# A change to a kernel

A Trainium2 kernel in Tile. Each change is traced through the code before it is run; then its result is given, and at the end why.

## The inputs

From the reference program:

~~~python
D_MODEL = 1024
BATCH = 1
SEQ = 2048
DEPTH = 1
DEC_BATCH = 8
DEC_SEQ = 4
PAST_LEN = 16384
PAGE_SIZE = 128
MIX_WIDTH = D_MODEL
DN_WIDTH = MIX_WIDTH // 2
DN_HEADS = 4
DN_HEAD_DIM = DN_WIDTH // DN_HEADS
GLA_WIDTH = MIX_WIDTH - DN_WIDTH
GLA_HEADS = 4
GLA_HEAD_DIM = GLA_WIDTH // GLA_HEADS
GLA_GATE_RANK = 16
GLA_GATE_NORM = 16.0
CONV_WIDTH = 4
DN_CHUNK = 64
GLA_CHUNK = 16
D_FF = 4 * D_MODEL
EPS = 1e-6
IN_SIZES = (3 * DN_WIDTH, DN_WIDTH, DN_HEADS, DN_HEADS, GLA_WIDTH, GLA_WIDTH, GLA_WIDTH, GLA_WIDTH, GLA_GATE_RANK)
IN_COLS = 3 * DN_WIDTH + DN_WIDTH + 2 * DN_HEADS + 4 * GLA_WIDTH + GLA_GATE_RANK
kernel_name = "hymba_gdn_gla_adaln_step"
_drawn_inputs = setup_inputs
def setup_inputs(seed: int = 0) -> dict:
    key = jax.random.key(seed)
    ks = jax.random.split(key, 24)
    nrm = jax.random.normal
    dt = jnp.exp(jax.random.uniform(ks[10], (DEPTH, DN_HEADS)) * (math.log(0.1) - math.log(0.001)) + math.log(0.001))
    return {
        "x_prompt": nrm(ks[0], (BATCH, SEQ, D_MODEL), jnp.float32),
        "x_sample": nrm(ks[1], (DEC_BATCH, DEC_SEQ, D_MODEL), jnp.float32),
        "state_dn_conv": nrm(ks[2], (DEPTH, DEC_BATCH, CONV_WIDTH - 1, 3 * DN_WIDTH), jnp.float32),
        "state_dn": 0.5 * nrm(ks[3], (DEPTH, DEC_BATCH, DN_HEADS, DN_HEAD_DIM, DN_HEAD_DIM), jnp.float32),
        "state_gla": 0.5 * nrm(ks[4], (DEPTH, DEC_BATCH, GLA_HEADS, GLA_HEAD_DIM, GLA_HEAD_DIM), jnp.float32),
        "c_prompt": nrm(ks[5], (BATCH, D_MODEL), jnp.float32),
        "c_sample": nrm(ks[6], (DEC_BATCH, D_MODEL), jnp.float32),
        "w_ada": 0.5 * D_MODEL ** -0.5 * nrm(ks[7], (DEPTH, D_MODEL, 6 * D_MODEL), jnp.float32),
        "b_ada": 0.01 * nrm(ks[8], (DEPTH, 6 * D_MODEL), jnp.float32),
        "w_norm1": 1.0 + 0.02 * nrm(ks[9], (DEPTH, D_MODEL), jnp.float32),
        "w_in": D_MODEL ** -0.5 * nrm(ks[11], (DEPTH, D_MODEL, IN_COLS), jnp.float32),
        "w_conv": CONV_WIDTH ** -0.5 * nrm(ks[12], (DEPTH, CONV_WIDTH, 3 * DN_WIDTH), jnp.float32),
        "dn_a_log": jnp.log(jax.random.uniform(ks[13], (DEPTH, DN_HEADS), jnp.float32, 1.0, 16.0)),
        "dn_dt_bias": dt + jnp.log(-jnp.expm1(-dt)),
        "w_dn_norm": 1.0 + 0.02 * nrm(ks[14], (DEPTH, DN_HEAD_DIM), jnp.float32),
        "w_gla_g2": GLA_GATE_RANK ** -0.5 * nrm(ks[15], (DEPTH, GLA_GATE_RANK, GLA_WIDTH), jnp.float32),
        "b_gla_g": 0.1 * nrm(ks[16], (DEPTH, GLA_WIDTH), jnp.float32),
        "w_gla_norm": 1.0 + 0.02 * nrm(ks[17], (DEPTH, GLA_HEAD_DIM), jnp.float32),
        "w_o": MIX_WIDTH ** -0.5 * nrm(ks[18], (DEPTH, MIX_WIDTH, D_MODEL), jnp.float32),
        "w_norm2": 1.0 + 0.02 * nrm(ks[19], (DEPTH, D_MODEL), jnp.float32),
        "w_up": D_MODEL ** -0.5 * nrm(ks[20], (DEPTH, D_MODEL, D_FF), jnp.float32),
        "w_down": D_FF ** -0.5 * nrm(ks[21], (DEPTH, D_FF, D_MODEL), jnp.float32),
        "w_norm_f": 1.0 + 0.02 * nrm(ks[22], (D_MODEL,), jnp.float32),
    }
def setup_inputs(seed=0):
    import zlib
    import numpy as np
    out = dict(_drawn_inputs(seed))
    spreads = {}
    factors = {'w_dn_norm': 8.0, 'w_gla_norm': 8.0, 'w_norm2': 6.025, 'w_norm_f': 2.813}
    for name, (base, spread) in spreads.items():
        noise = np.random.default_rng([zlib.crc32(name.encode()), seed]).standard_normal(out[name].shape)
        drawn = base * np.exp(spread * noise) if base else spread * noise
        out[name] = __import__('jax').numpy.asarray(drawn.astype(out[name].dtype))
    for name, factor in factors.items():
        out[name] = (out[name] * factor).astype(out[name].dtype)
    return out
~~~

## The kernel

This version passes the check below. Parts that the changes do not touch are left out, as marked.

~~~python
from contextlib import ExitStack
import numpy as np
import concourse.bass as bass
import concourse.tile as tile
from concourse import mybir
from concourse._compat import with_exitstack
F32 = mybir.dt.float32
F32R = mybir.dt.float32r
BF16 = mybir.dt.bfloat16
I32 = mybir.dt.int32
AF = mybir.ActivationFunctionType
ALU = mybir.AluOpType
ADD, SUB, MUL, MAX, MIN = ALU.add, ALU.subtract, ALU.mult, ALU.max, ALU.min
P = 128
D = 1024
NG = 4
# ... lines 17 to 19 left out
OFF = [32, 0, 0, 0]
# ... lines 21 to 24 left out
def _consts():
    i = np.arange(P)
    f = {}
    f["ident"] = np.eye(P)
# ... lines 29 to 54 left out
    def pack(d, at):
        o = 0
        for k, v in d.items():
            at[k] = (o, v.shape[1])
            o += v.shape[1]
# ... lines 60 to 63 left out
def tile_trunk(ctx: ExitStack, tc: tile.TileContext, a: dict):
    nc = tc.nc
    V, S, G, T, Y = nc.vector, nc.scalar, nc.gpsimd, nc.tensor, nc.sync
# ... lines 67 to 69 left out
    pp = ctx.enter_context(tc.tile_pool(name="pp", bufs=1, space=bass.MemoryType.PSUM))
    def gps():
        return pp.tile([P, 512], F32, name="gps", bufs=2)
    def mps():
        return pp.tile([P, 512], F32, name="mps", bufs=3)
    def cps():
        return pp.tile([P, 512], F32, name="cps", bufs=3)
    hp = ctx.enter_context(tc.tile_pool(name="hp", bufs=4))
    stage = ctx.enter_context(ExitStack())
    mp = stage.enter_context(tc.tile_pool(name="mp", bufs=1))
    sp = stage.enter_context(tc.tile_pool(name="sp", bufs=2))
    S.preload_act_table_set("natural_log_exp_and_others")
    cf = const.tile([P, CF.shape[1]], F32, name="cf")
    Y.dma_start(out=cf, in_=a["cf"])
    cb = const.tile([P, CB.shape[1]], BF16, name="cb")
# ... lines 85 to 91 left out
    ident, ones, triu = c32("ident"), c32("ones"), c32("triu")
# ... lines 93 to 96 left out
    def load(name, shape):
        t = const.tile(shape, F32, name=name)
        Y.dma_start(out=t, in_=a[name])
        return t
    cT = sp.tile([P, 512], F32, name="on", bufs=1)[:, 0:256].rearrange("p (k c) -> p k c", k=8)
    Y.dma_start(out=cT, in_=a["cT"])
# ... lines 103 to 106 left out
    whn = load("w_hn", [P, 2])
    bg = load("b_gla", [P, 4])
    cst = load("st_conv", [P, 12, 8, 3])
    def sigm(x):
        V.tensor_scalar(out=x, in0=x, scalar1=1e18, scalar2=None, op0=MIN)
        S.activation(out=x, in_=x, func=AF.Ln, bias=1.0)
        S.activation(out=x, in_=x, func=AF.Exp, scale=-1.0)
    cs = const.tile([P, 8, 32], F32, name="cs")
    S.activation(out=cs, in_=cT, func=AF.Exp, scale=-1.0)
# ... lines 116 to 118 left out
    def ada(cb, wt):
        ps = cps()
        for hf in range(2):
            w = wt[hf]
            Y.dma_start(out=w, in_=a["w_ada"][hf * 512:hf * 512 + 512, cb * 512:cb * 512 + 512].rearrange("(k p) c -> p k c", p=P))
# ... lines 124 to 127 left out
        pt = cps()
        for j in range(4):
            T.matmul(pt[:, 32 * j:32 * j + 32], lhsT=ms[:, j * P:(j + 1) * P], rhs=c32("id32"), start=True, stop=True)
        V.tensor_tensor(out=modT[:, 4 * cb:4 * cb + 4, :], in0=pt[:, 0:128].rearrange("p (j r) -> p j r", j=4)[:, :, 0:9],
                        in1=bada[:, 4 * cb:4 * cb + 4].unsqueeze(2).broadcast_to([P, 4, 9]), op=ADD)
    def mid_tiles():
        return [mp.tile([P, 4, 512], F32, name=t) for t in ("vt", "Um")]
# ... lines 135 to 137 left out
    def split(src, n=1024, nk=8):
        raw = wp.tile([P, 1088], F32, name="raw")
        Y.dma_start(out=raw[:, 0:n], in_=src)
        hi = wp.tile([P, 1088], F32R, name="wh")[:, 0:n]
        lo = wp.tile([P, 1088], F32R, name="wl")[:, 0:n]
        S.copy(out=hi, in_=raw[:, 0:n])
# ... lines 144 to 151 left out
    def proj(g, blk, h):
        w = split(a["w_in"][blk])
        out = []
        for c0, c1 in BLK[g]:
            ps = gps()
            prod(ps[:, 0:c1 - c0], w, (lambda k: h[0][:, k, c0:c1], lambda k: h[1][:, k, c0:c1]), range(8), range(8))
            out.append((ps[:, 0:c1 - c0], c0, c1))
        return out
    def sq_add(acc, k, x, eng=V):
        n = acc.shape[-1]
# ... lines 162 to 167 left out
    def sq_end(g, acc):
        tg = TG[g]
        rb = sp.tile([P, 544], F32, name="cv")
        for c0, c1 in BLK[g]:
            ps = mps()[:, 0:c1 - c0]
# ... lines 173 to 175 left out
        S.activation(out=r, in_=v, func=AF.Ln)
        S.activation(out=r, in_=r, func=AF.Exp, scale=-0.5)
# ... lines 178 to 183 left out
    def prep_h(g):
        off, tg = OFF[g], TG[g]
        hi = hp.tile([P, 8, 544], F32R, name="hb")
        lo = hp.tile([P, 8, 544], F32R, name="hb")
        wt = None
        xq = mid_tiles()
        for q in range(2):
            Y.dma_start(out=xq[q], in_=a["xT0"][:, 4 * q:4 * q + 4, 32:544] if g == 0 else a["xT"][g - 1, :, 4 * q:4 * q + 4, :])
        acc = sp.tile([P, 544], F32, name="cv")
        if g == 0:
            xs = sp.tile([P, 512], F32, name="t2", bufs=3)[:, 0:256].rearrange("p (k t) -> p k t", k=8)
            Y.dma_start(out=xs, in_=a["xT0"][:, :, 0:32])
# ... lines 196 to 202 left out
        if g == 0:
            wt = [hp.tile([P, 8, 544], F32, name="hb").rearrange("p k t -> p (k t)") for _ in range(2)]
# ... lines 205 to 230 left out
    def ts_tiles(g):
        v = mp.tile([P, 4, 256], F32, name="v", bufs=2)
        sm = sp.tile([P, 4, 16], F32, name="gsm")
        vs = sms = None
        if g == 0:
            vs = sp.tile([32, 256], F32, name="vs")
            sms = sp.tile([32, 16], F32, name="gsms")
        return v, sm, vs, sms
    def proj_ts(g, which, h, dst, q):
        nsm = 8 if which == 0 else 16
        nco = 256 + nsm
        v, sm, vs, sms = dst
        wh, wl = split(a["w_ts%d" % which][q], 4 * nco, 4)
        for n in ([-1] if g == 0 else []) + list(range(4)):
            ps = gps()[:, 0:nco]
            c0 = 0 if n < 0 else OFF[g] + n * P
            for kk in range(4):
                for i, (hh, w) in enumerate(((0, wh), (0, wl), (1, wh))):
                    T.matmul(ps, lhsT=h[hh][:, 4 * q + kk, c0:c0 + P], rhs=w[:, kk, :],
                             start=(kk == 0 and i == 0), stop=(kk == 3 and i == 2))
            vd, sd = (vs, sms[:, 0:nsm]) if n < 0 else (v[:, n, :], sm[:, n, 0:nsm])
            pv, pd = (ps[0:32, 0:256], ps[0:32, 256:nco]) if n < 0 else (ps[:, 0:256], ps[:, 256:nco])
            if q == 0:
                S.copy(out=vd, in_=pv)
                V.tensor_copy(out=sd, in_=pd)
# ... lines 256 to 261 stand in the diff
    def gate(g, ct, h, blk):
        for ps, c0, c1 in proj(g, blk, h):
            e = sp.tile([P, 512], F32, name="e", bufs=3)[:, 0:c1 - c0]
            S.activation(out=e, in_=ps, func=AF.Exp, scale=-1.0)
            sigm(e)
            V.tensor_tensor(out=e, in0=ps, in1=e, op=MUL)
            Y.dma_start(out=zscr[ct, :, GC[g] + c0:GC[g] + c1], in_=e)
    def head_out(pso, r, sc, dst, dn, alloc=None):
# ... lines 270 to 281 stand in the diff
            S.activation(out=j[0:r], in_=src[:, n, :], func=AF.Square, accum_out=acc[:, n:n + 1])
    def rsq(dst, src, mul, add, r):
        n = src.shape[-1]
        t = sp.tile([P, 8], F32, name="rsqt")
        V.tensor_scalar(out=t[0:r, 0:n], in0=src, scalar1=mul, scalar2=add, op0=MUL, op1=ADD)
        G.tensor_tensor(out=dst, in0=t[0:r, 0:n], in1=mhalf[0:r, 0:n], op=ALU.pow)
    Sg = [None] * 4
    Sd = [None] * 4
    g2s = const.tile([P, 512], F32R, name="g2s")
    wg2 = sp.tile([P, 512], F32, name="oc", bufs=1)[0:16]
    Y.dma_start(out=wg2, in_=a["w_g2"])
# ... lines 293 to 298 left out
    def gate_rank(g, sm, sms):
        off = OFF[g]
        todo = [(sm, 4, P, off)] + ([(sms, 1, 32, 0)] if g == 0 else [])
        for src, nt, r, c in todo:
            ps = mps()
            for n in range(nt):
                T.transpose(out=ps[0:16, n * r:(n + 1) * r], in_=src[:, n, :] if nt == 4 else src, identity=ident[0:r, 0:r])
            w = nt * r
            S.copy(out=ggT[0:16, c:c + w], in_=ps[0:16, 0:w])
            S.copy(out=ggT[64:80, c:c + w], in_=ps[0:16, 0:w])
            V.tensor_tensor(out=ggT[32:48, c:c + w], in0=ps[0:16, 0:w], in1=ggT[0:16, c:c + w].bitcast(F32), op=SUB)
    B3 = "p (b s) -> p b s"
    N4 = "p (n s) -> p n s"
    def gla_pre(g, hd):
        off, tg = OFF[g], TG[g]
        B = sp.tile([P, 544], F32, name="gB", bufs=1)
        for c0, c1 in BLK[g]:
            ps = mps()[:, 0:c1 - c0]
            T.matmul(ps, lhsT=g2s[:, hd * P:(hd + 1) * P], rhs=ggT[:, c0:c1], start=True, stop=True)
            e = sp.tile([P, 512], F32, name="e", bufs=3)[:, 0:c1 - c0]
            S.activation(out=e, in_=ps, func=AF.Abs, bias=bg[:, hd:hd + 1])
            S.activation(out=e, in_=e, func=AF.Exp, scale=-1.0)
            S.activation(out=e, in_=e, func=AF.Ln, bias=1.0)
            V.tensor_scalar(out=B[:, c0:c1], in0=ps, scalar1=bg[:, hd:hd + 1], scalar2=0.0, op0=ADD, op1=MIN)
            G.tensor_tensor(out=B[:, c0:c1], in0=B[:, c0:c1], in1=e, op=SUB)
        V.tensor_tensor_scan(out=B[:, 0:tg], data0=cbf("reset")[:, 32 - off:32 - off + tg], data1=B[:, 0:tg],
                             initial=0.0, op0=MUL, op1=ADD)
        Bp = B[:, off:tg]
        Bb = Bp.rearrange(B3, s=32)
        Bm = Bb[:, :, 15]
        Bl = Bp.rearrange(N4, s=P)[:, :, 127]
        arg = sp.tile([P, 512], F32, name="e", bufs=3)
        V.tensor_tensor(out=arg.rearrange(B3, s=32), in0=Bb, in1=Bm.unsqueeze(2).broadcast_to([P, 16, 32]), op=SUB)
        Kd = sp.tile([P, 512], F32, name="gK")
        S.activation(out=Kd, in_=arg, func=AF.Exp, scale=-1.0 / 16)
        Qm = sp.tile([P, 512], F32, name="gQ")
        S.activation(out=Qm, in_=arg, func=AF.Exp, scale=1.0 / 16)
        ex = sp.tile([P, 4, 6], F32, name="ex")
        el = sp.tile([P, 16], F32, name="el")
        eq = sp.tile([P, 16], F32, name="eq")
        eb = sp.tile([P, 4], F32, name="eb")
        Bm4 = Bm.rearrange("p (n i) -> p n i", i=4)
        o = 0
        for I in range(1, 4):
            V.tensor_tensor(out=ex[:, :, o:o + I], in0=Bm4[:, :, I:I + 1].broadcast_to([P, 4, I]), in1=Bm4[:, :, 0:I], op=SUB)
            o += I
        V.tensor_tensor(out=el.rearrange("p (n i) -> p n i", i=4), in0=Bl.unsqueeze(2).broadcast_to([P, 4, 4]), in1=Bm4, op=SUB)
        S.activation(out=ex, in_=ex, func=AF.Exp, scale=1.0 / 16)
        S.activation(out=el, in_=el, func=AF.Exp, scale=1.0 / 16)
        S.activation(out=eq, in_=Bm, func=AF.Exp, scale=1.0 / 16)
        S.activation(out=eb, in_=Bl, func=AF.Exp, scale=1.0 / 16)
        kqs = None
        if g == 0:
# ... lines 352 to 373 stand in the diff
        lq = mp.tile([P, 2, 512], F32, name="NL", bufs=2)
        kl, qd = lq[:, 0], lq[:, 1]
        V.tensor_tensor(out=kl.rearrange(B3, s=32), in0=Kd.rearrange(B3, s=32),
                        in1=el.unsqueeze(2).broadcast_to([P, 16, 32]), op=MUL)
        V.tensor_tensor(out=qd.rearrange(B3, s=32), in0=Qm.rearrange(B3, s=32),
                        in1=eq.unsqueeze(2).broadcast_to([P, 16, 32]), op=MUL)
        ko = sp.tile([P, 4, 6, 32], F32, name="ko", bufs=1)
        K4 = Kd.rearrange("p (n j s) -> p n j s", j=4, s=32)
        o = 0
        for I in range(1, 4):
# ... lines 384 to 386 left out
        K3 = Kd.rearrange(N4, s=P)
        Q3 = Qm.rearrange(N4, s=P)
        ps = mps()
        for n in range(4):
            T.transpose(out=ps[:, n * P:(n + 1) * P], in_=kl[:, n * P:(n + 1) * P], identity=ident)
        kd = sp.tile([P, 4, P], F32, name="gkd", bufs=1)
        S.copy(out=kd, in_=ps.rearrange(N4, s=P))
        at = sp.tile([P, 4, P], F32, name="gat", bufs=1)
        G.memset(at, 0.0)
        pa = mps().rearrange(N4, s=P)
        for I in range(4):
# ... lines 398 to 402 left out
        for I in range(1, 4):
# ... lines 404 to 407 left out
        for I in range(4):
            i0, i1 = 32 * I, 32 * I + 32
            V.copy_predicated(out=at[0:i1, :, i0:i1], mask=tmask[0:i1, i0:i1].unsqueeze(1).broadcast_to([i1, 4, 32]),
                              data=pa[0:i1, :, i0:i1])
        po = mps().rearrange(N4, s=P)
        hh = hd % 2
        for n in range(4):
            vv = v[:, n, hh * P:(hh + 1) * P]
            St = Sg[hd]
            if St is not None:
                T.matmul(po[:, n, :], lhsT=qd[:, n * P:(n + 1) * P], rhs=St, start=True, stop=False)
            T.matmul(po[:, n, :], lhsT=at[:, n, :], rhs=vv, start=(St is None), stop=True)
            pS = mps()[:, 0:P]
# ... lines 421 to 431 left out
        if g == 0:
            tasks.append(lambda: gla_sample(hd, kqs, kqs[:, 2], vs[:, hh * P:(hh + 1) * P]))
        if g == NG - 1:
            Y.dma_start(out=a["o_gla_p"][hd], in_=Sg[hd])
    def sample_tile(hd):
        t = mp.tile([P, 16, P], F32, name=("vt", "Um")[hd % 2])
        return t[:, 0:8], t[0:32, 8:16]
    def state_update(hd, S0, km, kd, u, dec, out_ap):
# ... lines 440 to 442 left out
        for q in range(2):
            ps = cps().rearrange(N4, s=P)
# ... lines 445 to 447 left out
        Y.dma_start(out=out_ap, in_=S0)
    def gla_sample(hd, kqs, Bs, vv):
        b4 = "p (b s) -> p b s"
        qs = sp.tile([P, 32], F32, name="qs", bufs=1)
        ks = sp.tile([P, 32], F32, name="ks", bufs=1)
        S.activation(out=qs, in_=Bs, func=AF.Exp, scale=1.0 / 16)
        S.activation(out=ks, in_=Bs, func=AF.Exp, scale=-1.0 / 16)
        V.scalar_tensor_tensor(out=qs, in0=qs, scalar=SCALE, in1=kqs[:, 1], op0=MUL, op1=MUL)
        V.tensor_tensor(out=ks, in0=ks, in1=kqs[:, 0], op=MUL)
        db = sp.tile([P, 8], F32, name="dbs", bufs=1)
        kl = sp.tile([P, 32], F32, name="kls", bufs=1)
        B4 = Bs.rearrange(b4, s=4)
        V.tensor_tensor(out=kl.rearrange(b4, s=4), in0=B4[:, :, 3:4].broadcast_to([P, 8, 4]), in1=B4, op=SUB)
        S.activation(out=kl, in_=kl, func=AF.Exp, scale=1.0 / 16)
        V.tensor_tensor(out=kl, in0=kl, in1=kqs[:, 0], op=MUL)
        S.activation(out=db, in_=B4[:, :, 3], func=AF.Exp, scale=1.0 / 16)
        S0, km = sample_tile(hd)
        Y.dma_start(out=S0, in_=a["st_gla"][:, hd])
        ps = cps()
# ... lines 467 to 470 left out
        ps = cps()
        T.matmul(ps[0:32, 0:32], lhsT=ks, rhs=qs, start=True, stop=True)
        T.transpose(out=ps[0:32, P:2 * P], in_=kl, identity=ident)
        at = sp.tile([32, 32], F32, name="ats", bufs=1)
        V.tensor_tensor(out=at, in0=ps[0:32, 0:32], in1=c32("tri_s")[0:32], op=MUL)
# ... lines 476 to 478 left out
        T.matmul(po, lhsT=at, rhs=vv, start=True, stop=False)
        T.matmul(po, lhsT=oi, rhs=ident, start=False, stop=True)
# ... lines 481 to 487 left out
    S.activation(out=negA, in_=dnp[:, 0:4], func=AF.Exp)
# ... lines 489 to 492 left out
    def dn_gates(src, r, nt, gd, be):
        x = sp.tile([P, 4, 4], F32, name="gx")[0:r, :, 0:nt]
        e = sp.tile([P, 4, 4], F32, name="ge")[0:r, :, 0:nt]
        av = src[:, :, 0:4].rearrange("p n h -> p h n")
        bv = src[:, :, 4:8].rearrange("p n h -> p h n")
        V.tensor_tensor(out=x, in0=av, in1=dnp[0:r, 4:8].unsqueeze(2).broadcast_to([r, 4, nt]), op=ADD)
        S.activation(out=e, in_=x, func=AF.Abs)
        S.activation(out=e, in_=e, func=AF.Exp, scale=-1.0)
        S.activation(out=e, in_=e, func=AF.Ln, bias=1.0)
        V.scalar_tensor_tensor(out=e, in0=x, scalar=0.0, in1=e, op0=MAX, op1=ADD)
        V.tensor_tensor(out=gd, in0=e, in1=negA[0:r].unsqueeze(2).broadcast_to([r, 4, nt]), op=MUL)
# ... lines 504 to 511 stand in the diff
        g2 = gd.rearrange("p h n -> p (h n)")
        ps = mps()
        T.matmul(ps[:, 0:16], lhsT=triu, rhs=g2, start=True, stop=True)
        pl = mps()
        T.matmul(pl[:, 0:16], lhsT=ones, rhs=g2, start=True, stop=True)
        pr_ = mps()
        T.matmul(pr_[0:16, 0:P], lhsT=g2, rhs=triu, start=True, stop=True)
        eG = sp.tile([P, 16], F32, name="eG")
# ... lines 520 to 522 left out
        S.activation(out=eG, in_=ps[:, 0:16], func=AF.Exp)
        S.activation(out=eL, in_=pl[:, 0:16], func=AF.Exp)
        V.tensor_copy(out=Gc, in_=ps[:, 0:16])
        V.tensor_tensor(out=kc, in0=pl[:, 0:16], in1=Gc, op=SUB)
        S.activation(out=kc, in_=kc, func=AF.Exp)
# ... lines 528 to 536 left out
        if g == 0:
            gs = sp.tile([32, 4], F32, name="gs", bufs=1)
            bs = sp.tile([32, 4], F32, name="bs", bufs=1)
            dn_gates(sms.unsqueeze(1), 32, 1, gs.unsqueeze(2), bs.unsqueeze(2))
            ps = mps()
# ... lines 542 to 546 left out
            pl = mps()
# ... lines 548 to 557 left out
            pb = mps()
# ... lines 559 to 562 left out
            eGb = sp.tile([P, 4, 32], F32, name="eGbs", bufs=1)
            S.activation(out=eGb, in_=pb[:, 0:128].rearrange("p (h t) -> p h t", h=4), func=AF.Exp)
            Da = sp.tile([32, 4, 32], F32, name="Das", bufs=1)
            Db = sp.tile([32, 4, 32], F32, name="Dbs", bufs=1)
            for hd in range(4):
                for dst, mk in ((Da, "mas"), (Db, "mbs")):
                    V.scalar_tensor_tensor(out=dst[:, hd], in0=pb[0:32, hd * 32:hd * 32 + 32], scalar=Gs[:, hd:hd + 1],
                                           in1=c32(mk)[0:32], op0=SUB, op1=ADD)
            S.activation(out=Da, in_=Da, func=AF.Exp)
# ... lines 572 to 578 stand in the diff
        off, tg = OFF[g], TG[g]
        raw = sp.tile([P, 515], F32, name="craw", bufs=1)
        xs = None
        for ps, c0, c1 in blocks:
            if c0 < off:
                xs = sp.tile([P, 8, 7], F32, name="xs")
                S.copy(out=xs[:, :, 3:7], in_=ps[:, 0:32].rearrange("p (b t) -> p b t", t=4))
                S.copy(out=raw[:, 3:3 + c1 - off], in_=ps[:, off:c1])
            else:
                S.copy(out=raw[:, 3 + c0 - off:3 + c1 - off], in_=ps)
        if g == 0:
            G.memset(raw[:, 0:3], 0.0)
        else:
            G.tensor_copy(out=raw[:, 0:3], in_=halo[0][:, ct, :])
        G.tensor_copy(out=halo[1][:, ct, :], in_=raw[:, 512:515])
        cp = dst[:, off:tg]
        V.tensor_scalar(out=cp, in0=raw[:, 0:512], scalar1=wconv[:, ct, 0:1], scalar2=None, op0=MUL)
        for i in range(1, 4):
            V.scalar_tensor_tensor(out=cp, in0=raw[:, i:i + 512], scalar=wconv[:, ct, i:i + 1], in1=cp, op0=MUL, op1=ADD)
        if g == 0:
            V.tensor_copy(out=xs[:, :, 0:3], in_=cst[:, ct])
            V.tensor_copy(out=cso[:, ct], in_=xs[:, :, 4:7])
            c4 = dst[:, 0:32].rearrange("p (b t) -> p b t", t=4)
            V.tensor_scalar(out=c4, in0=xs[:, :, 0:4], scalar1=wconv[:, ct, 0:1], scalar2=None, op0=MUL)
            for i in range(1, 4):
                V.scalar_tensor_tensor(out=c4, in0=xs[:, :, i:i + 4], scalar=wconv[:, ct, i:i + 1], in1=c4, op0=MUL, op1=ADD)
        e = sp.tile([P, 544], F32, name="ce", bufs=1)
        S.activation(out=e[:, 0:tg], in_=dst[:, 0:tg], func=AF.Exp, scale=-1.0)
        sigm(e[:, 0:tg])
        V.tensor_tensor(out=dst[:, 0:tg], in0=dst[:, 0:tg], in1=e[:, 0:tg], op=MUL)
    def bc4(x, hd, n=P):
        return x[:, hd * 4:hd * 4 + 4].unsqueeze(2).broadcast_to([P, 4, n])
    def decay_mat(hd, gm, mk):
        ps = mps()
        T.matmul(ps, lhsT=onesb[0:96], rhs=gm[0:96], start=True, stop=False)
        T.matmul(ps, lhsT=G3n[0:96], rhs=sel[0:96, hd].unsqueeze(2).broadcast_to([96, 4, P]), start=False, stop=False)
        T.matmul(ps, lhsT=identb, rhs=cbf(mk).unsqueeze(1).broadcast_to([P, 4, P]), start=False, stop=True)
        e = sp.tile([P, 512], F32, name="e", bufs=3)
        S.activation(out=e, in_=ps, func=AF.Exp, scale=1.0 if mk == "ma" else -1.0)
        return e.rearrange(N4, s=P)
    def dn_gm(hd):
        gm = sp.tile([P, 4, P], BF16, name="gm", bufs=1)
# ... lines 621 to 630 stand in the diff
        for n in range(4):
            T.transpose(out=ps[:, n * P:(n + 1) * P], in_=kT[:, off + n * P:off + (n + 1) * P], identity=ident)
        pv = ps.rearrange(N4, s=P)
        s4 = slice(hd * 4, hd * 4 + 4)
        if g == 0:
            V.tensor_copy(out=d["qv"][:, hd, 2], in_=kT[:, 0:32])
        row_sumsq(pv, P, 4, d["sk"][:, s4])
        V.tensor_tensor(out=d["kd"][:, hd], in0=pv, in1=bc4(d["kc"], hd), op=MUL)
        rsq(d["rk"][:, s4], d["sk"][:, s4], 1.0, EPS, P)
        V.tensor_tensor(out=d["c1"][:, s4], in0=d["be"][:, s4], in1=d["rk"][:, s4], op=MUL)
        V.scalar_tensor_tensor(out=d["nc"][:, s4], in0=d["c1"][:, s4], scalar=-1.0, in1=d["rk"][:, s4], op0=MUL, op1=MUL)
        V.tensor_tensor(out=d["c2"][:, s4], in0=d["nc"][:, s4], in1=d["eG"][:, s4], op=MUL)
        V.tensor_tensor(out=ex, in0=ex, in1=bc4(d["nc"], hd), op=MUL)
        pk = mps().rearrange(N4, s=P)
        for n in range(4):
            cc = slice(off + n * P, off + (n + 1) * P)
            T.matmul(pk[:, n, :], lhsT=kT[:, cc], rhs=kT[:, cc], start=True, stop=True)
        V.tensor_tensor(out=d["NL"][hd // 2][:, (hd % 2) * 4:(hd % 2) * 4 + 4, :], in0=pk, in1=ex, op=MUL)
    def dn_inverse(d):
        scr = dp.tile([16, 4, 32, 32], F32, name="scr")
        for pr in range(2):
            for b in range(4):
                Y.dma_start(out=scr[8 * pr:8 * pr + 8, b].rearrange("m i j -> i m j"),
                            in_=d["NL"][pr][32 * b:32 * b + 32, :, 32 * b:32 * b + 32])
        Lb = mp.tile([P, 4, 4, P], F32, name="vt")[0:64, 0:2].rearrange("p a b (c j) -> p (a b c) j", j=32)
        Y.dma_start(out=Lb, in_=scr.rearrange("m b i j -> (m b) i j"))
        Tb = mp.tile([P, 4, 4, P], F32, name="Um")[0:64, 0:2].rearrange("p a b (c j) -> p (a b c) j", j=32)
# ... lines 658 to 666 left out
        Y.dma_start(out=scr2.rearrange("m b i j -> (m b) i j"), in_=Tb)
        Um_ = mp.tile([P, 4, 4, P], F32, name="Um")
        d["Um"] = Um_
        for hd in range(4):
            Tm = sp.tile([P, 4, P], F32, name="t2", bufs=3)
            G.memset(Tm, 0.0)
            for b in range(4):
                Y.dma_start(out=Tm[32 * b:32 * b + 32, :, 32 * b:32 * b + 32],
# ... lines 675 to 682 left out
            S.copy(out=yt, in_=ps.rearrange(N4, s=P))
            p1 = cps().rearrange(N4, s=P)
            p2 = cps().rearrange(N4, s=P)
# ... lines 686 to 688 left out
            for q in (0, 64):
                V.tensor_copy(out=Tm[q + 32:q + 64, :, q:q + 32], in_=p1[q + 32:q + 64, :, q:q + 32])
                V.tensor_copy(out=Um[q:q + 32, :, q + 32:q + 64], in_=p2[q:q + 32, :, q + 32:q + 64])
            ps = cps().rearrange(N4, s=P)
            for n in range(4):
                T.matmul(ps[0:64, n, 0:64], lhsT=NL[64:128, n, 0:64], rhs=Um[64:128, n, 64:128], start=True, stop=True)
            yt = sp.tile([P, 4, P], F32, name="t2", bufs=3)
            S.copy(out=yt[0:64, :, 0:64], in_=ps[0:64, :, 0:64])
            ps = cps().rearrange(N4, s=P)
# ... lines 698 to 708 stand in the diff
        ps = mps()
        T.matmul(ps, lhsT=onesb[0:96], rhs=gm[0:96], start=True, stop=True)
        qd = d["qd"][:, hd]
        S.activation(out=qd, in_=ps, func=AF.Exp)
        V.tensor_tensor(out=qd, in0=qd, in1=qT[:, off:tg], op=MUL)
        pq = mps().rearrange(N4, s=P)
        for n in range(4):
            cc = slice(off + n * P, off + (n + 1) * P)
            T.matmul(pq[:, n, :], lhsT=kT[:, cc], rhs=qT[:, cc], start=True, stop=True)
        V.tensor_tensor(out=d["at"][:, hd], in0=pq, in1=ex, op=MUL)
        ps = mps()
        for n in range(4):
            T.transpose(out=ps[:, n * P:(n + 1) * P], in_=qT[:, off + n * P:off + (n + 1) * P], identity=ident)
        row_sumsq(ps.rearrange(N4, s=P), P, 4, d["sq"][:, s4])
# ... lines 723 to 732 stand in the diff
        V.tensor_tensor(out=d["vt"][:, hd], in0=ps.rearrange(N4, s=P), in1=bc4(d["c1"], hd), op=MUL)
        if g == 0:
            V.tensor_copy(out=d["qv"][:, hd, 1], in_=vT[:, 0:32])
    def dn_chain(g, d):
        off = OFF[g]
        eL, c2, s2 = d["eL"], d["c2"], d["s2"]
        for n in range(4):
            po = cps().rearrange(N4, s=P)
            c0 = off + n * P
            for hd in range(4):
# ... lines 743 to 745 left out
                if St is not None:
                    ps = cps()[:, 0:P]
                    T.matmul(ps, lhsT=d["kT"][:, hd, cc], rhs=St, start=True, stop=True)
                    r = sp.tile([P, P], F32, name="rr", bufs=3)
                    V.scalar_tensor_tensor(out=r, in0=ps, scalar=c2[:, i:i + 1], in1=d["vt"][:, hd, n, :], op0=MUL, op1=ADD)
# ... lines 751 to 754 left out
                u = sp.tile([P, P], F32, name="uu", bufs=3)
                S.copy(out=u, in_=ps)
                ps = cps()[:, 0:P]
                T.matmul(ps, lhsT=d["kd"][:, hd, n, :], rhs=u, start=True, stop=True)
                T.matmul(po[:, hd, :], lhsT=d["at"][:, hd, n, :], rhs=u, start=True, stop=(St is None))
                if St is not None:
                    T.matmul(po[:, hd, :], lhsT=d["qd"][:, hd, n * P:(n + 1) * P], rhs=St, start=False, stop=True)
                if St is None:
                    Sd[hd] = const.tile([P, P], F32, name="Sd%d" % hd)
                    V.tensor_copy(out=Sd[hd], in_=ps)
                else:
                    V.scalar_tensor_tensor(out=St, in0=St, scalar=eL[:, i:i + 1], in1=ps, op0=MUL, op1=ADD)
            so = sp.tile([P, 4], F32, name="so")
            ro = sp.tile([P, 4], F32, name="ro")
            row_sumsq(po, P, 4, so)
            sl = s2.rearrange("p (h n) -> p h n", n=4)[:, :, n]
            V.tensor_tensor(out=so, in0=so, in1=sl, op=MUL)
            V.tensor_tensor(out=so, in0=so, in1=sl, op=MUL)
            rsq(ro, so, 1.0 / P, EPS, P)
            V.tensor_tensor(out=ro, in0=ro, in1=sl, op=MUL)
            head_out(po, P, ro, oscr[0:4, :, GC[g] + c0:GC[g] + c0 + P].rearrange("c p t -> p c t"), 0, cps)
        if g == NG - 1:
            for hd in range(4):
                Y.dma_start(out=a["o_dn_p"][hd], in_=Sd[hd])
    def dn_sample(hd, kT, qT, vT, d):
# ... lines 780 to 782 left out
        Y.dma_start(out=S0, in_=a["st_dn"][:, hd])
        ps = cps()
        for i, x in enumerate((kT, qT, vT)):
            T.transpose(out=ps[0:32, i * P:(i + 1) * P], in_=x, identity=ident)
        kqv = ps.rearrange(N4, s=P)
# ... lines 788 to 800 left out
        kq = sp.tile([P, 8, 2, 4], F32, name="kqs", bufs=1)
        V.tensor_copy(out=kq[:, :, 0, :], in_=kT.rearrange("p (b t) -> p b t", t=4))
        V.tensor_tensor(out=kq[:, :, 1, :], in0=qT.rearrange("p (b t) -> p b t", t=4),
                        in1=d["eGb"][:, hd].rearrange("p (b t) -> p b t", t=4), op=MUL)
        ps = cps()
# ... lines 806 to 809 left out
        ps = cps()
        T.transpose(out=ps[0:32, 0:P], in_=kqS[:, 0], identity=ident)
        T.matmul(ps[0:32, P:P + 32], lhsT=kT, rhs=kT, start=True, stop=True)
        T.matmul(ps[0:32, P + 32:P + 64], lhsT=kT, rhs=qT, start=True, stop=True)
        r = t32("rrs")
# ... lines 815 to 817 left out
        at = t32("ats", 32)
        V.tensor_tensor(out=at, in0=ps[0:32, P + 32:P + 64], in1=d["Da"][:, hd], op=MUL)
        NT = t32("NTs", 32)
        V.transpose(out=NT, in_=N)
        ps = cps()
# ... lines 823 to 827 left out
        ps = cps()
# ... lines 829 to 832 left out
        T.matmul(po, lhsT=at, rhs=u, start=True, stop=False)
        T.matmul(po, lhsT=kqS[:, 1], rhs=ident, start=False, stop=True)
# ... lines 835 to 842 left out
    def prep_o(g, to, tz):
        tg = TG[g]
        hi = hp.tile([P, 8, 544], F32R, name="hb")
        lo = hp.tile([P, 8, 544], F32R, name="hb")
        for k in range(8):
            o = sp.tile([P, 544], F32, name=to)
            z = sp.tile([P, 544], F32, name=tz)
            Y.dma_start(out=o[:, 0:tg], in_=oscr[k, :, GC[g]:GC[g] + tg])
            Y.dma_start(out=z[:, 0:tg], in_=zscr[k, :, GC[g]:GC[g] + tg])
            V.tensor_tensor(out=o[:, 0:tg], in0=o[:, 0:tg], in1=z[:, 0:tg], op=MUL)
            S.copy(out=hi[:, k, 0:tg], in_=o[:, 0:tg])
            V.tensor_tensor(out=lo[:, k, 0:tg], in0=o[:, 0:tg], in1=hi[:, k, 0:tg].bitcast(F32), op=SUB)
        return hi, lo
    tasks = []
# ... lines 857 to 915 stand in the diff
    mp = ctx.enter_context(tc.tile_pool(name="mp2", bufs=1))
    sp = ctx.enter_context(tc.tile_pool(name="sp2", bufs=2))
    turn = [0]
    def bps():
        turn[0] += 1
        return gps() if turn[0] % 5 in (0, 2) else cps()
    UX, UA = ["x%d" % i for i in range(8)], ["a%d" % i for i in range(8)]
    def gated_add(out, ps, gv, x, c0, c1, off):
# ... lines 924 to 931 left out
    def out_proj(g, oh, ol, xk):
        tg = TG[g]
        acc = sp.tile([P, 544], F32, name="cv")
        for k in range(8):
            w = split(a["w_o"][k])
            xr = sp.tile([P, 544], F32, name="xr")
            Y.dma_start(out=xr[:, 0:tg], in_=a["xT0"][:, k, :] if g == 0 else a["xT"][g - 1, :, k, :])
            for c0, c1 in BLK[g]:
                ps = bps()[:, 0:c1 - c0]
                prod(ps, w, (lambda q: oh[:, q, c0:c1], lambda q: ol[:, q, c0:c1]), range(8), range(8))
                gated_add(xk(k), ps, 16 + k, xr, c0, c1, OFF[g])
            sq_add(acc[:, 0:tg], k, xk(k))
        return acc
    def norm2(g, acc, xk):
        off, tg = OFF[g], TG[g]
        rb = sq_end(g, acc)
        hi = hp.tile([P, 8, 544], F32R, name="hb")
        lo = hp.tile([P, 8, 544], F32R, name="hb")
# ... lines 950 to 967 left out
        for c0, c1 in BLK[g]:
# ... lines 969 to 976 left out
    def down(w, g, ah, dd, k, xk):
        for c0, c1 in BLK[g]:
# ... lines 979 to 981 left out
            gated_add(xk(k), ps, 40 + k, xk(k), c0, c1, OFF[g])
    o_next = [h, None]
    for half in range(2):
# ... lines 985 to 987 left out
        if half == 0:
            o_next[1] = prep_o(1, "xo", "zo")
        hh = []
        for i, g in enumerate(gs):
            acc = out_proj(g, *o_next[i], xs[i])
            hh.append(norm2(g, acc, xs[i]))
# ... lines 994 to 1006 left out
        if half == 0:
            o_next = [prep_o(2, "xo", "zo"), prep_o(3, "xo", "zo")]
        for i, g in enumerate(gs):
            tg = TG[g]
            acc = sp.tile([P, 544], F32, name="cv")
# ... lines 1012 to 1018 left out
            for k in range(8):
                t = xs[i](k)
                V.scalar_tensor_tensor(out=t, in0=t, scalar=wn[:, 2, k:k + 1], in1=rb[:, 0:tg], op0=MUL, op1=MUL)
                Y.dma_start(out=a["o_y"][k, :, GC[g]:GC[g] + tg], in_=t)
def _blocks(w):
    k, n = w.shape
    return np.ascontiguousarray(w.reshape(k // P, P, n // P, P).transpose(2, 1, 0, 3)).reshape(n // P, P, (k // P) * P)
def _layout(x):
# ... lines 1027 to 1039 left out
    for pr in range(2):
        for base in (gk, gq, gr):
            cols += [base + P * (2 * pr), base + P * (2 * pr + 1)]
    for pr in range(2):
        for base in (k, q, v, z):
            cols += [base + P * (2 * pr), base + P * (2 * pr + 1)]
# ... lines 1046 to 1048 left out
    for i, t in enumerate((t0, t1)):
        f["w_ts%d" % i] = t.reshape(2, 4, P, t.shape[1]).transpose(0, 2, 1, 3).reshape(2, P, -1)
# ... lines 1051 to 1064 left out
_OUTS = {"o_y": (8, P, 2080), "o_conv_p": (P, 12, 3), "o_dn_p": (4, P, P), "o_gla_p": (4, P, P),
         "o_conv_s": (P, 12, 8, 3), "o_dn_s": (4, P, 8, P), "o_gla_s": (4, P, 8, P)}
def _outputs(r):
# ... lines 1068 to 1071 left out
    cs = r["o_conv_s"].transpose(2, 3, 1, 0).reshape(1, 8, 3, 1536)
# ... lines 1073 to 1075 left out
def kernel(**inputs):
# ... lines 1077 to 1081 left out
    for name, arr in arrays.items():
        aps[name] = nc.dram_tensor(name, arr.shape, mybir.dt.from_np(arr.dtype), kind="ExternalInput").ap()
    for name, shape in _OUTS.items():
        aps[name] = nc.dram_tensor(name, shape, F32, kind="ExternalOutput").ap()
# ... lines 1086 to 1089 left out
~~~

## The check

Each version is built for the chip and then run in the instruction-level simulator with its race detector on. The run must end, and the outputs must be finite and agree with the reference within bounds. A version can fail by a data race, a semaphore race, a deadlock, NaN or inf, wrong values, a read of memory that it has not written, or a refusal by the build. The simulator fills memory that was never written with NaN and refuses most reads of bytes that still belong to an earlier tile. Tile gives a tile its slot at its first write; tiles of one tag take their slots in the order in which the code first writes them, while other ready work may be reordered; a deadlock over slots is found when the kernel is built.

## Change 1, to the kernel above

~~~diff
--- before.py
+++ after.py
@@ -256,6 +256,16 @@
             else:
                 V.tensor_tensor(out=vd, in0=vd, in1=pv, op=ADD)
                 V.tensor_tensor(out=sd, in0=sd, in1=pd, op=ADD)
+    post, late = [], []
+    def step(gemm, after=None):
+        was, now = late[:], post[:]
+        late.clear()
+        post.clear()
+        gemm()
+        for f in was + now:
+            f()
+        if after:
+            post.append(after)
     oscr = dp.tile([8, P, 2080], F32, name="oscr", bufs=1)
     zscr = dp.tile([8, P, 2080], F32, name="zscr", bufs=1)
     GC = [0, 544, 1056, 1568]
@@ -270,12 +280,14 @@
         nt = sc.shape[-1]
         on = sp.tile([P, 4, P], F32, name="on", bufs=1)
         V.tensor_tensor(out=on[0:r, 0:nt], in0=pso, in1=sc.unsqueeze(2).broadcast_to([r, nt, P]), op=MUL)
-        pt = (alloc or mps)()
-        for n in range(nt):
-            T.transpose(out=pt[:, n * r:(n + 1) * r], in_=on[0:r, n, :], identity=ident[0:r, 0:r])
-        oc = sp.tile([P, 512], F32, name="oc", bufs=1)[:, 0:nt * r]
-        S.activation(out=oc, in_=pt[:, 0:nt * r], func=AF.Copy, scale=whn[:, dn:dn + 1])
-        Y.dma_start(out=dst, in_=oc if len(dst.shape) == 2 else oc.rearrange(N4, s=r))
+        def rest():
+            pt = (alloc or mps)()
+            for n in range(nt):
+                T.transpose(out=pt[:, n * r:(n + 1) * r], in_=on[0:r, n, :], identity=ident[0:r, 0:r])
+            oc = sp.tile([P, 512], F32, name="oc", bufs=1)[:, 0:nt * r]
+            S.activation(out=oc, in_=pt[:, 0:nt * r], func=AF.Copy, scale=whn[:, dn:dn + 1])
+            Y.dma_start(out=dst, in_=oc if len(dst.shape) == 2 else oc.rearrange(N4, s=r))
+        late.append(rest)
     def row_sumsq(src, r, nt, acc):
         j = sp.tile([P, P], BF16, name="junk")
         for n in range(nt):
@@ -352,22 +364,21 @@
             kqs = sp.tile([P, 3, 32], F32, name="gkq", bufs=4)
             V.tensor_copy(out=kqs[:, 2], in_=B[:, 0:32])
         return Kd, Qm, ex, el, eq, eb, kqs
-    def gla_proj(g, hd, h, pre):
-        off = OFF[g]
-        Kd, Qm, kqs = pre[0], pre[1], pre[6]
-        base = (hd // 2) * 6 + hd % 2
-        for ps, c0, c1 in proj(g, base, h):
+    def gla_k(g, hd, h, pre):
+        off, Kd, kqs = OFF[g], pre[0], pre[6]
+        for ps, c0, c1 in proj(g, (hd // 2) * 6 + hd % 2, h):
             l = max(c0, off)
             V.tensor_tensor(out=Kd[:, l - off:c1 - off], in0=Kd[:, l - off:c1 - off], in1=ps[:, l - c0:], op=MUL)
             if c0 < off:
                 S.copy(out=kqs[:, 0], in_=ps[:, 0:32])
-        for ps, c0, c1 in proj(g, base + 2, h):
+    def gla_q(g, hd, h, pre):
+        off, Qm, kqs = OFF[g], pre[1], pre[6]
+        for ps, c0, c1 in proj(g, (hd // 2) * 6 + 2 + hd % 2, h):
             l = max(c0, off)
             V.scalar_tensor_tensor(out=Qm[:, l - off:c1 - off], in0=ps[:, l - c0:], scalar=SCALE,
                                    in1=Qm[:, l - off:c1 - off], op0=MUL, op1=MUL)
             if c0 < off:
                 S.copy(out=kqs[:, 1], in_=ps[:, 0:32])
-        gate(g, 4 + hd, h, base + 4)
     def gla_mix(g, hd, pre, v, vs):
         off = OFF[g]
         Kd, Qm, ex, el, eq, eb, kqs = pre
@@ -504,8 +515,7 @@
         S.activation(out=be, in_=bv, func=AF.Exp, scale=-1.0)
         V.tensor_scalar(out=be, in0=be, scalar1=1.0, scalar2=None, op0=ADD)
         V.reciprocal(out=be, in_=be)
-    def dn_decay(g, sm, sms):
-        d = {}
+    def dn_decay(g, d, sm, sms):
         gd = sp.tile([P, 4, 4], F32, name="gd")
         be = sp.tile([P, 4, 4], F32, name="be")
         dn_gates(sm, P, 4, gd, be)
@@ -572,7 +582,6 @@
             S.activation(out=Db, in_=Db, func=AF.Exp, scale=-1.0)
             d.update(bs=bs, eGs=eGs, kcs=kcs, eLs=eLs, eGb=eGb, Da=Da, Db=Db)
             d["qv"] = sp.tile([P, 4, 3, 32], F32, name="qvs", bufs=1)
-        return d
     halo = [None, None]
     cso = const.tile([P, 12, 8, 3], F32, name="cso")
     def conv(g, ct, blocks, dst):
@@ -621,10 +630,11 @@
         G.tensor_tensor(out=gm[0:96], in0=sel[0:96, hd].unsqueeze(2).broadcast_to([96, 4, P]),
                         in1=G3[0:96].unsqueeze(1).broadcast_to([96, 4, P]), op=MUL)
         return gm
-    def dn_k(g, hd, h, d):
+    def dn_kproj(g, hd, h, d):
+        conv(g, 4 + hd, proj(g, 12 + (hd // 2) * 8 + hd % 2, h), d["kT"][:, hd])
+    def dn_k(g, hd, d):
         off, tg = OFF[g], TG[g]
         kT = d["kT"][:, hd]
-        conv(g, 4 + hd, proj(g, 12 + (hd // 2) * 8 + hd % 2, h), kT)
         gm = dn_gm(hd)
         ex = decay_mat(hd, gm, "mb")
         ps = mps()
@@ -698,11 +708,12 @@
             for n in range(4):
                 T.matmul(ps[0:64, n, 0:64], lhsT=Tm[0:64, n, 0:64], rhs=yt[0:64, n, 0:64], start=True, stop=True)
             V.tensor_copy(out=Um[0:64, :, 64:128], in_=ps[0:64, :, 0:64])
-    def dn_q(g, hd, h, d):
+    def dn_qproj(g, hd, h, d):
+        d["qT", hd] = sp.tile([P, 544], F32, name="cv")
+        conv(g, hd, proj(g, 12 + (hd // 2) * 8 + 2 + hd % 2, h), d["qT", hd])
+    def dn_q(g, hd, d):
         off, tg = OFF[g], TG[g]
-        kT = d["kT"][:, hd]
-        qT = sp.tile([P, 544], F32, name="cv")
-        conv(g, hd, proj(g, 12 + (hd // 2) * 8 + 2 + hd % 2, h), qT)
+        kT, qT = d["kT"][:, hd], d["qT", hd]
         s4 = slice(hd * 4, hd * 4 + 4)
         gm = dn_gm(hd)
         ex = decay_mat(hd, gm, "ma")
@@ -723,10 +734,12 @@
         rsq(d["s2"][:, s4], d["sq"][:, s4], 1.0 / SCALE ** 2, EPS / SCALE ** 2, P)
         if g == 0:
             V.tensor_copy(out=d["qv"][:, hd, 0], in_=qT[:, 0:32])
-    def dn_v(g, hd, h, d):
+    def dn_vproj(g, hd, h, d):
+        d["vT", hd] = sp.tile([P, 544], F32, name="cv")
+        conv(g, 8 + hd, proj(g, 12 + (hd // 2) * 8 + 4 + hd % 2, h), d["vT", hd])
+    def dn_v(g, hd, d):
         off, tg = OFF[g], TG[g]
-        vT = sp.tile([P, 544], F32, name="cv")
-        conv(g, 8 + hd, proj(g, 12 + (hd // 2) * 8 + 4 + hd % 2, h), vT)
+        vT = d["vT", hd]
         ps = mps()
         for n in range(4):
             T.transpose(out=ps[:, n * P:(n + 1) * P], in_=vT[:, off + n * P:off + (n + 1) * P], identity=ident)
@@ -857,59 +870,79 @@
     def task():
         if tasks:
             tasks.pop(0)()
-    h = prep_h(0)
-    for g in range(NG):
+    nxt = [prep_h(0)]
+    ts_all = {}
+    def group(g):
+        h = nxt[0]
+        d, pre = {}, {}
         ts = [ts_tiles(g) for _ in range(2 if g == 0 else 1)]
-        for q in range(2):
-            for i in range(len(ts)):
-                proj_ts(g, i, h, ts[i], q)
-        d = dn_decay(g, ts[0][1], ts[0][3])
+        def ts_first():
+            for q in range(2):
+                for i in range(len(ts)):
+                    proj_ts(g, i, h, ts[i], q)
+        def ts_second():
+            if g:
+                ts.append(ts_tiles(g))
+                for q in range(2):
+                    proj_ts(g, 1, h, ts[1], q)
+        def decays():
+            dn_decay(g, d, ts[0][1], ts[0][3])
+        def first_pre():
+            gate_rank(g, ts[1][1], ts[1][3])
+            pre[0] = gla_pre(g, 0)
+        def keys(hd):
+            dn_k(g, hd, d)
+            if g:
+                task()
+        def next_pre(hd):
+            if hd < 3:
+                pre[hd + 1] = gla_pre(g, hd + 1)
+        def mix(hd):
+            gla_mix(g, hd, pre[hd], ts[hd // 2][0], ts[hd // 2][2])
+            if hd == 1:
+                nxt[0] = prep_h(g + 1) if g < NG - 1 else prep_o(0, "cv", "cv")
+            task()
+        step(ts_first, decays)
         t = hp.tile([P, 8, 544], F32, name="hb").rearrange("p k t -> p (k t)")
         d["kT"] = t[:, 0:2176].rearrange("p (h t) -> p h t", h=4)
         d["kd"] = t[:, 2176:4224].rearrange("p (h n t) -> p h n t", h=4, n=4)
         d["NL"] = [mp.tile([P, 8, P], F32, name="NL", bufs=2) for _ in range(2)]
-        halo = [halo[-1], sp.tile([P, 12, 3], F32, name="halo")]
+        halo[:] = [halo[-1], sp.tile([P, 12, 3], F32, name="halo")]
         for hd in range(4):
-            dn_k(g, hd, h, d)
-            if g:
-                task()
-        dn_inverse(d)
-        t = hp.tile([P, 8, 544], F32, name="hb").rearrange("p k t -> p (k t)")
-        d["qd"] = t[:, 0:2048].rearrange("p (h t) -> p h t", h=4)
-        d["at"] = t[:, 2048:4096].rearrange("p (h n t) -> p h n t", h=4, n=4)
+            step(lambda: dn_kproj(g, hd, h, d), lambda hd=hd: keys(hd))
         for hd in range(4):
-            dn_q(g, hd, h, d)
+            step(lambda: dn_qproj(g, hd, h, d), lambda hd=hd: dn_q(g, hd, d))
+            if hd == 0:
+                dn_inverse(d)
+                t = hp.tile([P, 8, 544], F32, name="hb").rearrange("p k t -> p (k t)")
+                d["qd"] = t[:, 0:2048].rearrange("p (h t) -> p h t", h=4)
+                d["at"] = t[:, 2048:4096].rearrange("p (h n t) -> p h n t", h=4, n=4)
         for hd in range(4):
-            gate(g, hd, h, 12 + (hd // 2) * 8 + 6 + hd % 2)
+            step(lambda: gate(g, hd, h, 12 + (hd // 2) * 8 + 6 + hd % 2))
+        step(ts_second, first_pre)
         d["vt"] = mp.tile([P, 4, 4, P], F32, name="vt")
         for hd in range(4):
-            dn_v(g, hd, h, d)
-        dn_chain(g, d)
-        if g == 0:
-            Y.dma_start(out=a["o_conv_s"], in_=cso)
-            d0 = d
-            for hd in range(4):
-                tasks.append(lambda hd=hd: dn_sample(hd, d0["qv"][:, hd, 2], d0["qv"][:, hd, 0], d0["qv"][:, hd, 1], d0))
-        if g:
-            ts.append(ts_tiles(g))
-            for q in range(2):
-                proj_ts(g, 1, h, ts[1], q)
-        gate_rank(g, ts[1][1], ts[1][3])
-        pre = gla_pre(g, 0)
+            step(lambda: dn_vproj(g, hd, h, d), lambda hd=hd: dn_v(g, hd, d))
         for hd in range(4):
-            gla_proj(g, hd, h, pre)
-            nxt_pre = gla_pre(g, hd + 1) if hd < 3 else None
-            gla_mix(g, hd, pre, ts[hd // 2][0], ts[hd // 2][2])
-            pre = nxt_pre
-            if hd == 1:
-                nxt = prep_h(g + 1) if g < NG - 1 else prep_o(0, "cv", "cv")
-            task()
-        h = nxt
+            step(lambda: gla_k(g, hd, h, pre[hd]))
+            if hd == 0:
+                dn_chain(g, d)
+                if g == 0:
+                    Y.dma_start(out=a["o_conv_s"], in_=cso)
+                    for i in range(4):
+                        tasks.append(lambda i=i: dn_sample(i, d["qv"][:, i, 2], d["qv"][:, i, 0], d["qv"][:, i, 1], d))
+            step(lambda: gla_q(g, hd, h, pre[hd]), lambda hd=hd: next_pre(hd))
+            step(lambda: gate(g, 4 + hd, h, (hd // 2) * 6 + 4 + hd % 2), lambda hd=hd: mix(hd))
         if g == 0:
             for blk in range(4, 12):
                 tasks.append(lambda blk=blk: ada(blk, mid_tiles()))
+    for g in range(NG):
+        group(g)
+    step(lambda: None)
+    h = nxt[0]
     while tasks:
         task()
+    step(lambda: None)
     mod_scale(a2, 32, 1, 0, 8)
     Y.dma_start(out=a["o_conv_p"], in_=halo[1])
     stage.close()
~~~

### Trace

1. The diff, hunk by hunk.
- Hunk 1 adds the lists `post` and `late`, and `step`.
- Hunk 2, `head_out`: the `on` write (tag "on", `bufs=1`) stays. The PSUM tile `pt`, its transposes, `oc` (tag "oc", `bufs=1`) and the store move into `rest`, appended to `late`.
- Hunk 3 splits `gla_proj` into `gla_k` and `gla_q`, and the gate call moves to the loop.
- Hunks 4 and 5: `dn_decay` fills a passed `d`.
- Hunks 6 to 8 split `dn_k`, `dn_q` and `dn_v` into projection and remainder. `d["qT", hd]` and `d["vT", hd]` are "cv" tiles.
- Hunk 9 puts the main loop into `group(g)`, made of `step` calls, moves `dn_chain` behind the first `gla_k`, and lets `mix(3)` run in the next group.

2. `step` by hand. `was, now = late[:], post[:]`, both lists are cleared, `gemm()` is traced, then `was + now` are called, then `after` goes to `post`. So an `after` runs one step later, behind that step's projection. A `rest` also runs one step later, unless it was queued between steps, in which case the next `step` takes it. Flush at the end: the first `step(lambda: None)` runs `mix(3)` of group 3, the `while tasks` loop follows, and the second runs what is then in `late`. No closure is left behind.

3. Are names set before they are read? In group 0, `step(ts_first, decays)` runs first. `d["kT"]` is set before `dn_kproj(0)`. `decays` runs behind that projection, and `keys(0)` one step later, so `d["kc"]` and `d["sk"]` exist. `keys(3)` runs in the step of `dn_qproj(0)`, and `dn_inverse(d)` follows that step; all four `dn_k` therefore precede it. `dn_q(0)` runs in the next step, after `d["qd"]` is set. `first_pre` runs in the step of `dn_vproj(0)`, before `gla_k(0)` evaluates `pre[0]`. `dn_v(3)` runs in the step of `gla_k(0)`, before `dn_chain`. The late-bound `hd` in un-defaulted lambdas is called at once inside `step`, so it holds the current value.

4. Halo. `halo[:] = [halo[-1], ...]` mutates the list that `conv` reads, and every projection of the previous group was traced before it. Group 0 takes the memset branch.

5. Does "cv" (pool default 2) run short? `dn_qproj(1)` writes its tile while head 0's is still live, which makes two. `dn_q(0)` then reads head 0's, and `dn_qproj(2)` takes that slot. "gK" and "gQ" hold `pre[hd]` and `pre[hd+1]`; `next_pre(hd+1)` comes after `mix(hd)`. Both fit.

6. Tags "vt" and "Um" (`bufs=1`). `d["Um"]` lives from `dn_inverse` to `dn_chain`. The task calls in that span: `keys(3)` is before the inverse and `mix(0)` is after the chain. No task falls between. Tasks of group 0: the ada entries are appended before `mix(3)` appends `gla_sample(3)`, so that one runs later, in group 2. Its `kqs` ("gkq", `bufs=4`) and `vs` are allocated in group 0 only and survive.

7. Tag "on", question: can a second `on` be written while the first still awaits its transposes? `dn_chain` stands between two steps: `step(lambda: gla_k(...))`, then `dn_chain(g, d)`, then `step(lambda: gla_q(...))`. Inside it, `for n in range(4)` ends with `head_out(po, P, ro, ..., 0, cps)`. `step` is a new name and the body of `dn_chain` is untouched, so no flush sits inside, even in its unprinted lines. Trip n=0 writes `on` number 0 and queues its `rest`. Trip n=1 writes `on` number 1, which needs the only slot. That slot is released once the last accessor of number 0 is done, and those accessors are the transposes in a `rest` traced after trip 3.

8. Could the scheduler hoist those transposes, since other ready work may be reordered? They write `pt = (alloc or mps)()` with `alloc` equal to `cps`, three banks. Tiles of one tag are first written in code order, so this `pt` comes after every `cps` tile of trips 1, 2 and 3. By hand:
- n=1: `po` is filled. Its release needs the multiply into `on` number 1, which is blocked. One bank is held.
- n=2: `ps` tiles rotate in the other two banks, then this trip's `po` stays held for the same reason. Two banks are held.
- n=3, hd=0: `Sd[0]` exists, so `ps` for `kT` against `St` uses the third bank, then the `kd` product `ps` takes and frees it, and `po` takes it. Three banks are held.
- n=3, hd=1: `ps = cps()[:, 0:P]` finds no bank. The bank of trip 1 waits for `on` number 1, that for the transposes of number 0, and those for a `cps` tile that must come after this one.

The circle closes. Finding: a slot deadlock in group 0, independent of data. The unprinted lines 743 to 745 and 751 to 754 can only add `cps` demand; they cannot call `rest`.

9. Could VectorE's own order save it? The multiply of n=1 precedes the VectorE work of n=2 in the code. If VectorE work were held behind it, the stall would merely come earlier. Either way no path frees `on` number 0.

10. The same tag elsewhere. `mix(hd)` runs `gla_mix` and then `task()`, both within one batch. The `head_out` calls there are on lines left out, so nothing is built on them.

11. Tag "hb" (`bufs=4`): two tiles of `h`, one for kT/kd and one for qd/at. `prep_h(g+1)` in `mix(1)` comes after the chain, so two are free. Tag "NL": `lq` of `mix(3)` in the old group is written before the new `dn_k(0)`. "gsm" and "v": the second tile of group 1 comes after `mix(3)` of group 0. None of these forms a circle.

12. Operands: the moved lines keep engines, shapes and memories. Nothing new reads unwritten bytes, and no new instruction has GpSimd touch PSUM.

13. Weighing. Data flow, closures and the other tags hold up in the printed code. The one fault is that `head_out` holds a single-buffer `on` across a delay while `dn_chain` calls it four times before any flush. It holds on every schedule and would be found when the kernel is built, before values are computed. The forecast is a deadlock over slots.

Verdict before the run: it deadlocks (chance of passing: 4 in 100).

### Result

The version deadlocked.

~~~text
DeadlockException: Deadlock detected!
Tile kqs_3710 (needed by I-3711, InstTensorCopy from kernel.py::815) is waiting for a slot of tag 'kqs' (without tag= or offset=, a tile's tag is its name) of pool 'sp' (bufs=1); all of that tag's slots are held by kqs_3229.
Tile Um_3618 (needed by I-3620, InstDMACopy from kernel.py::191) is waiting for a slot of tag 'Um' (without tag= or offset=, a tile's tag is its name) of pool 'mp' (bufs=1); all of that tag's slots are held by Um_1334.
Tile vt_3204 (needed by I-3205, InstDMACopy from kernel.py::796) is waiting for a slot of tag 'vt' (without tag= or offset=, a tile's tag is its name) of pool 'mp' (bufs=1); all of that tag's slots are held by vt_2148.
Tile on_2725 (needed by I-2726, InstTensorTensor from kernel.py::282) is waiting for a slot of tag 'on' (without tag= or offset=, a tile's tag is its name) of pool 'sp' (bufs=1); all of that tag's slots are held by on_2657.
Tile cps_2795 (needed by I-2806, InstMatmult from kernel.py::772) is waiting for a slot of tag 'cps' (without tag= or offset=, a tile's tag is its name) of pool 'pp' (bufs=3); all of that tag's slots are held by cps_2659, cps_2727, cps_2804.
Tile kls_4962 (needed by I-4963, InstTensorTensor from kernel.py::471) is waiting for a slot of tag 'kls' (without tag= or offset=, a tile's tag is its name) of pool 'sp' (bufs=1); all of that tag's slots are held by kls_4821.
Tile qs_4955 (needed by I-4957, InstActivation from kernel.py::464) is waiting for a slot of tag 'qs' (without tag= or offset=, a tile's tag is its name) of pool 'sp' (bufs=1); all of that tag's slots are held by qs_4814.
Tile ks_4956 (needed by I-4958, InstActivation from kernel.py::465) is waiting for a slot of tag 'ks' (without tag= or offset=, a tile's tag is its name) of pool 'sp' (bufs=1); all of that tag's slots are held by ks_4815.
[cut]
~~~

## Trying a fix

Steps 7 and 8 found this: `on_2725` at line 282 waits for `on_2657`, while `cps_2795` finds `cps_2659`, `cps_2727` and `cps_2804` holding all three banks. The message is cut. A repair must trace the pending `rest` before `head_out` writes the next `on`, for every caller.

~~~diff
--- before.py
+++ after.py
@@ -279,4 +279,6 @@
     def head_out(pso, r, sc, dst, dn, alloc=None):
         nt = sc.shape[-1]
+        while late:
+            late.pop(0)()
         on = sp.tile([P, 4, P], F32, name="on", bufs=1)
         V.tensor_tensor(out=on[0:r, 0:nt], in0=pso, in1=sc.unsqueeze(2).broadcast_to([r, nt, P]), op=MUL)
~~~

Each pending `rest` is traced before the next `on` is written, so its transposes can release the slot. In `dn_chain` the current `po` holds one `cps` bank and the pending `pt` takes another, so three suffice. `step` copies and clears `late` first, hence nothing runs twice, and a last `rest` stays delayed. The other waits look like consequences of the stalled chain. The remaining risk is a second slot circle in the regrouped samples or left-out lines. Chance of passing: 85 in 100.

The patched version passed the check.

The run confirms that the slot circle is gone and that no second fault shows in the check; the patched version was not run on a chip. The loop cures the fault: the closure that frees `on` is traced before `on` is written again. It gives up part of the delay, since in `dn_chain` the first three `rest` calls no longer wait for the next `step`. Its effect on the sample calls was not tested alone. The try's "A repair must" says too much: more slots for the tag "on", enough for every pending `on`, would also let the multiplies run and free the `po` banks in `dn_chain`; that was not run. Nor does the message show that every caller needed the repair.

## Why change 1 failed

Two stated rules decide the case: a tile gets its slot at its first write, and tiles of one tag are first written in code order. So the deferred `pt` could not overtake the later `cps` tiles.

The third bank stays held in trip 3, head 0. The reader of the `kd` product overwrites `St`, so it must follow the `qd` matmul, which reads `St` into `po`. That `po` has no bank for its first write.

Before the change, `head_out` transposed `on` at once, and that protected these lines.

On a chip. The build stops while the instructions are being ordered, so no program exists and nothing reaches a chip.

The trace in hindsight. The forecast was right. Step 7 decided it, together with the rule in step 8 that `pt` comes after the later `cps` tiles.

Step 8 is false in one place: "then the `kd` product `ps` takes and frees it, and `po` takes it". The `kd` product keeps the third bank, since its reader overwrites `St` only after the `qd` matmul. The jam is therefore at head 0's `po`, I-2806, not at "n=3, hd=1".

Step 8 also leaned on left-out lines, which "can only add `cps` demand". Step 10 left open the calls of `head_out` in the batch of `gla_mix` and `task()`. The patched version also empties the queue there, so its pass does not show whether those calls needed it.

To carry over. When the consumer of a tile is deferred into a queued closure, count how many times the producer runs before the queue is flushed, and compare that with the slots of the tile's tag. Then check whether the closure's own tile must be first written after tiles that are waiting on that producer.
